# A change to a kernel

A Trainium2 kernel in raw Bass. Each change is traced through the code before it is run; then its result is given, and at the end why.

## The inputs

From the reference program:

~~~python
D_MODEL = 2048
BATCH = 1
SEQ = 256
DEPTH = 2
N_MIXERS = 4
EPS = 1e-6
SSM_D_INNER = 2 * D_MODEL
SSM_HEAD_DIM = 64
SSM_N_HEADS = SSM_D_INNER // SSM_HEAD_DIM
SSM_N_GROUPS = 8
SSM_HEADS_PER_GROUP = SSM_N_HEADS // SSM_N_GROUPS
SSM_D_STATE = 128
SSM_CONV = 4
SSM_CHUNK = 128
SSM_CONV_DIM = SSM_D_INNER + 2 * SSM_N_GROUPS * SSM_D_STATE
SSM_IN_DIM = SSM_D_INNER + SSM_CONV_DIM + SSM_N_HEADS
NSA_N_HEADS = 16
NSA_HEAD_DIM = D_MODEL // NSA_N_HEADS
NSA_KV_GROUPS = 4
NSA_HEADS_PER_GROUP = NSA_N_HEADS // NSA_KV_GROUPS
NSA_KV_DIM = NSA_KV_GROUPS * NSA_HEAD_DIM
NSA_CMP_STRIDE = 16
NSA_CMP_BLOCK = 2 * NSA_CMP_STRIDE
NSA_CMP_HIDDEN = 256
NSA_SEL_BLOCK = 64
NSA_TOP_N = 16
NSA_WINDOW = 512
NSA_Q_BLOCK = 32
NSA_IN_DIM = NSA_N_HEADS * NSA_HEAD_DIM + 6 * NSA_KV_DIM + 3 * NSA_N_HEADS
NSA_FORCE = 1e4
GDN_QK_HEADS = 16
GDN_V_HEADS = 32
GDN_HEAD_DIM = 128
GDN_KEY_DIM = GDN_QK_HEADS * GDN_HEAD_DIM
GDN_VAL_DIM = GDN_V_HEADS * GDN_HEAD_DIM
GDN_CONV = 4
~~~

The reference program's inputs, by name, type and shape:

~~~text
x: float32 [1, 256, 2048]
mix_norm: float32 [2, 2048]
ffn_norm: float32 [2, 2048]
ssm_w_in: float32 [1, 2048, 10304]
ssm_conv_w: float32 [1, 4, 6144]
ssm_conv_b: float32 [1, 6144]
ssm_dt_bias: float32 [1, 64]
ssm_a_log: float32 [1, 64]
ssm_d: float32 [1, 64]
ssm_norm: float32 [1, 4096]
ssm_w_out: float32 [1, 4096, 2048]
nsa_w_in: float32 [1, 2048, 5168]
nsa_q_norm: float32 [1, 128]
nsa_k_norm: float32 [1, 128]
nsa_cmp_pos: float32 [1, 32, 128]
nsa_cmp_k_w1: float32 [1, 4096, 256]
nsa_cmp_k_w2: float32 [1, 256, 128]
nsa_cmp_v_w1: float32 [1, 4096, 256]
nsa_cmp_v_w2: float32 [1, 256, 128]
nsa_w_out: float32 [1, 2048, 2048]
gdn_w_in: float32 [0, 2048, 12352]
gdn_conv_w: float32 [0, 4, 8192]
gdn_a_log: float32 [0, 32]
gdn_dt_bias: float32 [0, 32]
gdn_norm: float32 [0, 128]
gdn_w_out: float32 [0, 4096, 2048]
sgu_w_in: float32 [0, 2048, 8192]
sgu_norm: float32 [0, 4096]
sgu_w_s: float32 [0, 16, 128, 128]
sgu_b_s: float32 [0, 16, 128]
sgu_w_out: float32 [0, 4096, 2048]
ffn_w_gu: float32 [2, 2048, 11264]
ffn_conv_w: float32 [2, 3, 5632]
ffn_conv_b: float32 [2, 5632]
ffn_w_down: float32 [2, 5632, 2048]
~~~

## The kernel

This version passes the check below. Parts that the changes do not touch are left out, as marked.

~~~python
from contextlib import ExitStack
import numpy as np
import concourse.bass as bass
from concourse import mybir
P = 128
T = 256
L = 128
D_TILES = 2048 // P
RING = 4
UNIT = 8
WARM = 16
EPS = 1e-6
# ... lines 13 to 16 left out
HEADS = GROUPS * GH
S_TILES = XT_G * GROUPS
FFN_TILES = 5632 // P
KVG = 4
HPG = 4
NCMP = T // 16 - 1
CMP_L = 32
CMP_N = 2 * KVG * NCMP
KVS_ORDER = [0, 1, 2, 3, 8, 9, 10, 11, 4, 5, 6, 7, 12, 13, 14, 15]
CMP_GAPS = [3, 4, 5, 5, 6, 7, 8, 8, 9, 10, 11, 11, 12, 13, 14, 14]
# ... lines 27 to 32 stand in the diff
ALU = mybir.AluOpType
AX = mybir.AxisListType
UNITS_OF = {16: [8, 8], 32: [8, 8, 8, 8], 44: [8, 7, 7, 8, 7, 7]}
CONST = {}
# ... lines 37 to 44 left out
class Phase:
    def __init__(self, before, blocks, tiles, dram, first_tile=0, per_body=2, banks=None, together=1, first_banks=None):
        self.unit0 = before.unit0 + before.units if before else 0
        self.tile0 = before.tile0 + before.tiles if before else 0
        self.blocks, self.tiles, self.dram, self.first = blocks, tiles, dram, first_tile
# ... lines 50 to 62 left out
    def plan(self, i):
        return self.first_order if isinstance(i, int) and i == 0 else self.order
    def ends(self, i):
        return {v: k for v, (k, c) in enumerate(self.plan(i)) if c == len(self.cuts) - 1}
class Woven(Phase):
    def __init__(self, before, blocks, tiles, dram, tile_order, gaps, inner):
        super().__init__(before, blocks, tiles, dram, 0, tiles)
        self.tile_order, self.inner = tile_order, inner
        self.order, at = [], 0
        for k in range(tiles):
            self.order += [(k, 0), (k, 1)]
            for _ in range(gaps.count(k)):
                self.order.append((None, at))
                at += 1
# ... lines 77 to 82 left out
    def source(self, v):
        k, c = self.order[v]
        n = UNIT * P
        if k is None:
            part = slice(c % 8 * n // 2, (c % 8 + 1) * n // 2)
            return self.inner[c // 8 * 2:c // 8 * 2 + 2, :, part].rearrange("m p n -> p m n")
        return self.dram[self.tile_order[k], :, c * n:(c + 1) * n]
def trunk(nc, x_in, consts_in, head_in, w_ssm_in, w_ssm_out, w_gu0, w_gu1, w_down0, w_down1, w_nsa_in,
# ... lines 91 to 106 left out
    ctx = ExitStack()
    with ctx:
        def sb(name, shape, dt=F32, on=None):
            return (on or ctx).enter_context(nc.sbuf_tensor(name, shape, dt))
        def sem(name):
            return ctx.enter_context(nc.semaphore(name))
# ... lines 113 to 119 left out
        ident = sb("ident", [P, P])
# ... lines 121 to 154 left out
        with ExitStack() as st:
            with ExitStack() as st2:
                cin = [sb(f"cin{i}", [P, CMP_L * CMP_N], F32R, st2) for i in range(2)]
            o_nsa = sb("o_nsa", [P, D_TILES, 2 * T], F32R, st)
            kv = sb("kv", [P, 24, T], F32, st)
            q = sb("q", [P, D_TILES, T], F32, st)
            chid = sb("chid", [P, 4, KVG * NCMP], F32, st)
            w2 = sb("w2", [P, 4, P], F32, st)
            kvt = sb("kvt", [P, KVG, 4, P], F32, st)
# ... lines 164 to 175 stand in the diff
            nm = sb("nm", [P, HPG, 6], F32, st)
            den = sb("den", [P, HPG, 6], F32, st)
            cf = sb("cf", [P, HPG, 6], F32, st)
            cin_f = [q[:, 8 * i:8 * i + 8].rearrange("p a t -> p (a t)")[:, 0:CMP_L * KVG * NCMP].rearrange(
                "p (l g n) -> p l g n", l=CMP_L, g=KVG) for i in range(2)]
            ksq = [q[:, 2 * n:2 * n + 2].rearrange("p a t -> p (a t)") for n in range(4)]
            kcsq = q[:, 8, 0:KVG * NCMP]
            halves = [q[0:CMP_N, 9 + i] for i in range(2)]
            fold = sb("fold", [P, KVG * NCMP], F32, st)
            krs = sb("krs", [P, 4 * KVG], F32, st)
            kdiag = q[:, 0:8].rearrange("p a t -> p (a t)").rearrange("p (n k) -> p n k", k=L)
            keys = [kc[:, 0:2, NCMP:], kc[:, 2:4, NCMP:], kv[:, 16:18], kv[:, 18:20]]
            krc = sb("krc", [P, KVG * NCMP], F32, st)
            q_st, qsq = q[:, 0:HPG], q[:, HPG:2 * HPG]
# ... lines 190 to 196 stand in the diff
            return ps[p.banks[k % len(p.banks)]]
        cum_dram = nc.dram_tensor("cum_scratch", (HEADS, T), F32, kind="Internal").ap()
        raw_landed = [sem(f"raw_landed{i}") for i in range(RING)]
# ... lines 200 to 229 left out
        h_formed, hid_rounded, hid_ready = sem("h_formed"), sem("hid_rounded"), sem("hid_ready")
        w2_landed, cin_formed, cin_rounded, cin_ready = sem("w2_landed"), sem("cin_formed"), sem("cin_rounded"), sem("cin_ready")
# ... lines 232 to 237 stand in the diff
        gexp_ready, gsig_step, gt_done, gt_ready = sem("gexp_ready"), sem("gsig_step"), sem("gt_done"), sem("gt_ready")
        qsq_ready, qss_done, qstd_ready, rq_step = sem("qsq_ready"), sem("qss_done"), sem("qstd_ready"), sem("rq_step")
        floor_set, mask_zero, mask_ready = sem("floor_set"), sem("mask_zero"), sem("mask_ready")
        cmp_masked, cmp_max = sem("cmp_masked"), sem("cmp_max")
        staged, scores_done, masked, nm_ready, exp_done = sem("staged"), sem("scores_done"), sem("masked"), sem("nm_ready"), sem("exp_done")
        den_step, cf_ready, probs_ready, turned_p, pt0_ready = sem("den_step"), sem("cf_ready"), sem("probs_ready"), sem("turned_p"), sem("pt0_ready")
        o_done, pt1_ready, o_rounded, o_ready = sem("o_done"), sem("pt1_ready"), sem("o_rounded"), sem("o_ready")
# ... lines 245 to 261 left out
        def norm_weight(n, m):
            at = CONST["ffn_norm" if n % 2 else "mix_norm"] + n // 2 * D_TILES
            return cst[:, bass.ds(m + at, 1)]
        EARLY_UNITS, LATE_UNITS = [0, 1, 4, 7], [4, 5, 6, 7]
        def is_body(i, n):
            return isinstance(i, int) and i == n
        OPENING = [(0, 0), (1, 0), (0, 1), (1, 1)]
        def q_bodies(eng, body, attend):
            body(0)
            body(1)
            with eng.Fori(2, KVG) as g:
                body(g)
            for v in range(8):
                attend(KVG - 1, v)
        block = ctx.enter_context(nc.Block())
        @block.sync
        def _(sp):
            def load(p):
                def body(i):
                    for v in range(p.body):
                        w = p.unit0 + v + i * p.body
                        slot = (p.unit0 + v) % RING
                        if not isinstance(w, int) or w >= RING:
# ... lines 285 to 290 left out
                        if is_body(w, 1) or is_body(w, 2):
# ... lines 292 to 307 left out
        def _(act):
# ... lines 309 to 311 left out
            def round_unit(c, n, i=0, step=0):
# ... lines 313 to 318 left out
                act.activation(w_hi[:, slot, 0:n * P], raw[:, slot, 0:n * P], ACT.Copy).then_inc(unit_rounded, 1)
            def take_cross(p, i, k, n=T):
# ... lines 321 to 325 left out
                act.activation(cross[:, (p.tile0 + k) % 2, 0:n], bank(p, i, k)[:, n:2 * n], ACT.Copy).then_inc(cross_copied, 1)
# ... lines 327 to 339 left out
            for k in range(4):
                act.wait_ge(xy_ready, k + 1)
                act.activation(xn[:, 4 * k:4 * k + 4, 0:T], xy[k][:], ACT.Copy).then_inc(xn_rounded, 1)
# ... lines 343 to 354 left out
            def conv_first(p, g, k, c):
# ... lines 356 to 358 left out
                act.activation(cv[:], xpad[:, 3:3 + T], ACT.Identity, scale=cst[:, bass.ds(n * 4 + (CONST["ssm_conv_w"] + 3), 1)],
                               bias=cst[:, bass.ds(n + CONST["ssm_conv_b"], 1)]).then_inc(conv_begun, 1)
# ... lines 361 to 372 left out
            def scan_sbt(g):
                act.wait_ge(turned, g + 1)
                act.activation(sbt[:], ps[4][:, 0:3 * L], ACT.Copy).then_inc(sbt_ready, 1)
# ... lines 376 to 385 left out
            def scan_state(g):
                act.wait_ge(state_done, g + 1)
                act.activation(xw[:], ps[4][:], ACT.Copy).then_inc(state_ready, 1)
# ... lines 389 to 394 left out
            def scan_round(g):
                act.wait_ge(yn_ready, g + 1)
                act.activation(y_ssm[:, bass.ds(g * XT_G, XT_G), 0:T], yz[:], ACT.Copy).then_inc(y_rounded, 1)
            def ssm_body(g, nxt, scan=True):
                p = ph["ssm"]
                for v in range(p.body):
# ... lines 401 to 416 left out
                    elif v == 10:
                        act.wait_ge(cum_ready, 2)
                        act.activation(wcum[0:HEADS, 6], wcum[0:HEADS, 5], ACT.Copy, scale=-1.0).then_inc(ncum_ready, 1)
                        act.activation(wcum[0:HEADS, 7, 0], wcum[0:HEADS, 5, 0], ACT.Exp, scale=-1.0,
                                       bias=wcum[0:HEADS, 5, 0, L - 1:L]).then_inc(wend_ready, 1)
                    elif v == 14:
                        act.wait_ge(tk_formed, 1)
                        act.activation(tk[:], ps[3][:, 0:5 * HEADS].rearrange("p (a h) -> p a h", a=5), ACT.Copy).then_inc(tk_ready, 1)
# ... lines 425 to 438 left out
            def weighted(n, m, p):
                act.wait_ge(tile_out, p.tile0 + 1 + m)
                act.activation(xn[:, bass.ds(m, 1), 0:T], resid[:, bass.ds(m, 1)], ACT.Copy, scale=norm_weight(n, m)).then_inc(xn_rounded, 1)
# ... lines 442 to 457 left out
            def ffn(l, p_gu, p_down):
                def body(j, nxt):
                    jj = j + l * FFN_TILES
                    gate_at = 2 if is_body(j, 0) else 1
                    for v in range(4):
# ... lines 463 to 467 left out
                        if v == gate_at + 1:
                            act.wait_ge(tile_out, p_gu.tile0 + 1 + 2 * j)
                            act.wait_ge(gate_act, jj)
                            act.activation(gcv[:], gpad[:, 2:2 + T], ACT.Identity,
                                           scale=cst[:, bass.ds(j * 3 + (CONST["ffn_conv_w"] + 3 * l * FFN_TILES + 2), 1)],
                                           bias=cst[:, bass.ds(j + (CONST["ffn_conv_b"] + l * FFN_TILES), 1)]).then_inc(gconv_begun, 1)
# ... lines 474 to 477 left out
                        if v == 3:
                            take_cross(p_gu, j, 1)
                            act.wait_ge(h_formed, jj + 1)
                            act.activation(hid[:, bass.ds(j, 1), 0:T], up[:].rearrange("p (o t) -> p o t", o=1), ACT.Copy).then_inc(hid_rounded, 1)
# ... lines 482 to 485 left out
            def plain_tiles(p, body_extra=None):
                def body(i, nxt):
                    for v in range(p.body):
                        round_unit(p.unit0 + RING + v, nxt[v], i, p.body)
                        if v == 2 and p is ph["kvc"] and is_body(i, 0):
# ... lines 491 to 499 left out
            def cin_round(i):
                act.wait_ge(cin_formed, i + 1)
                act.activation(cin[i][:, 0:CMP_L * CMP_N].rearrange("p (l n) -> p l n", l=CMP_L)[:, :, 0:KVG * NCMP],
                               cin_f[i].rearrange("p l g n -> p l (g n)"), ACT.Copy).then_inc(cin_rounded, 1)
# ... lines 504 to 507 left out
            def key_std():
                act.wait_ge(kss_done, 1)
                act.activation(krs[:], ps[6][:, 0:4 * KVG], ACT.Sqrt, scale=1.0 / P, bias=eps[:, 0:1]).then_inc(kstd_ready, 1)
            def cmp_copy(i):
                act.wait_ge(unit_used, p.unit0 + p.inner_at[8 * i + 7] + 1)
                act.wait_ge(cin_ready, 2)
                act.activation(halves[i], ps[7][0:CMP_N, 0:T], ACT.Copy).then_inc(cmp_copied, 1)
# ... lines 515 to 518 left out
            def values_turned(g):
                act.wait_ge(vt_done, g + 1)
                act.activation(kvt[:, g].rearrange("p a d -> p (a d)"), ps[2 + g][:], ACT.Copy).then_inc(vt_ready, 1)
# ... lines 522 to 535 left out
            def exps(G, h):
                u = h % 3
                act.wait_ge(nm_ready, G * HPG + (h + 1))
                for b in range(3):
                    for c in range(2):
                        rows = prc[:, u, c, 0:NCMP] if b == 0 else prs[u][:, b - 1, 0:L] if c == 0 else prs[u][:, b - 1, L:3 * L]
                        last = act.activation(rows, rows, ACT.Exp, scale=rq[:, c, h:h + 1],
                                              bias=nm[:, h, 2 * b + c:2 * b + c + 1], accum_out=den[:, h, 2 * b + c:2 * b + c + 1])
                last.then_inc(exp_done, 1)
# ... lines 545 to 554 stand in the diff
                    act.wait_ge(qss_done, G + 1)
                    act.wait_ge(exp_done, HPG * G)
                    act.activation(rq[:], ps[6][:, 0:2 * HPG].rearrange("p (c h) -> p c h", c=2), ACT.Sqrt,
                                   bias=eps[:, 1:2]).then_inc(qstd_ready, 1)
                if 3 <= v <= 6:
# ... lines 560 to 572 stand in the diff
                    if not is_body(g, 0):
                        attend(g - 1, v)
                    elif v == 0:
# ... lines 576 to 580 left out
                    elif v == 2:
                        values_turned(3)
                        act.wait_ge(kcmp_done, 1)
                        act.activation(kcsq, ps[6][:, 0:KVG * NCMP], ACT.Square).then_inc(ksq_ready, 1)
                    elif v == 4:
                        act.wait_ge(kss_done, 2)
# ... lines 587 to 592 stand in the diff
            q_bodies(act, q_body, last_attend)
            out_tiles(ph["nsa_out"], 3)
            ffn(1, ph["gu1"], ph["down1"])
        @block.tensor
        def _(pe):
            def gemm_unit(p, i, v, x, n=T):
                k, cut = p.plan(i)[v]
                k0, slot = sum(p.cuts[:cut]), (p.unit0 + v) % RING
# ... lines 601 to 603 left out
                if p.first_banks and is_body(i, 1):
                    pe.wait_ge(tile_out, p.tile0)
                elif cut == 0 and not (p.first_banks and is_body(i, 0)) and (not isinstance(i, int) or t + i * p.per_body >= before):
# ... lines 607 to 609 left out
            def blocks(acc, x, kbs, slot, n_blocks, n=T, quarters=False):
                for b, kb in enumerate(kbs):
                    cols = slice(b * P, (b + 1) * P)
# ... lines 613 to 615 left out
                    mm = pe.matmul(acc[:, 0:2 * n], w_hi[:, slot, cols], x[:, kb, 0:2 * n], start=False, stop=(kb == n_blocks - 1),
                                   skip_group_check=True)
                mm.then_inc(unit_used, 1)
            def cmp_unit(p, v, u):
# ... lines 620 to 625 left out
                for b in range(4):
                    l = u % 8 * 4 + b
                    rows = cin[i][:, l * CMP_N:(l + 1) * CMP_N]
                    hi, lo = (w[:, slot].rearrange("p (m n) -> p m n", m=2)[:, :, b * P:(b + 1) * P] for w in (w_hi, w_lo))
                    pe.matmul(acc, rows, hi, start=(l == 0), stop=False)
                    mm = pe.matmul(acc, rows, lo, start=False, stop=(l == CMP_L - 1))
                mm.then_inc(unit_used, 1)
            def cmp_fold(i):
# ... lines 634 to 637 left out
                for f in range(2):
                    mm = pe.matmul(ps[FOLD_BANK[i]][:, f * KVG * NCMP:(f + 1) * KVG * NCMP], halves[i][:, f * P:(f + 1) * P],
                                   fold[0:CMP_N], start=True, stop=True)
                mm.then_inc(cmp_folded, 1)
# ... lines 642 to 662 left out
            for c in range(4):
                pe.wait_ge(xsq_ready, c + 1)
                for m in range(4):
                    mm = pe.matmul(ps[2][:, 0:T], ones[:], xsq[c][:, m], start=(c + m == 0), stop=(c + m == 6))
            mm.then_inc(ssum_done, 1)
# ... lines 668 to 674 left out
            def turn_dt():
                pe.wait_ge(ncum_ready, 1)
                pe.wait_ge(wend_ready, 1)
                for a, src in enumerate((wcum[0:HEADS, 4, 0], wcum[0:HEADS, 4, 1], wcum[0:HEADS, 6, 0], wcum[0:HEADS, 6, 1],
                                         wcum[0:HEADS, 7, 0])):
                    mm = pe.transpose(ps[3][:, a * HEADS:(a + 1) * HEADS], src, ident[0:HEADS, 0:HEADS])
                mm.then_inc(tk_formed, 1)
            def scan_turn(g):
# ... lines 683 to 687 left out
                for c in range(2):
                    cut = slice(c * L, (c + 1) * L)
# ... lines 690 to 692 left out
                pe.transpose(ps[4][:, 2 * L:3 * L], bc[:, 0, 0:L], ident[:]).then_inc(turned, 1)
# ... lines 694 to 697 left out
            def scan_y(g):
# ... lines 699 to 701 left out
                for h in range(GH):
# ... lines 703 to 706 left out
                    mm = pe.matmul(y[:, L:T], xw[:, xh], cex[:, h], start=False, stop=True)
                mm.then_inc(y_done, 1)
# ... lines 709 to 754 left out
            def key_sums():
                pe.wait_ge(ksq_ready, 4)
                for a in range(4 * KVG):
                    mm = pe.matmul(ps[6][:, a:a + 1], ksq[a // 4][:, (a % 4) * L:(a % 4 + 1) * L], ones[:, 0:1], start=True, stop=True)
                mm.then_inc(kss_done, 1)
# ... lines 760 to 764 left out
            def turn_values(g):
                pe.wait_ge(tile_out, ph["kvs"].tile0 + 12 + g + 1)
                pe.wait_ge(k_ready, g + 1)
                for a in range(4):
                    tile = (12, 20)[a // 2] + g
                    mm = pe.transpose(ps[2 + g][:, a * P:(a + 1) * P], kv[:, tile, (a % 2) * L:(a % 2 + 1) * L], ident[:])
                mm.then_inc(vt_done, 1)
# ... lines 772 to 782 left out
            def compressed():
                pe.wait_ge(w2_landed, 16)
                pe.wait_ge(chid_ready, 2)
                for m in range(2):
                    mm = pe.matmul(ps[6][:, 0:KVG * NCMP], w2[:, m], chid[:, m], start=(m == 0), stop=(m == 1))
                mm.then_inc(kcmp_done, 1)
                for g in range(KVG):
                    for m in range(2):
                        mm = pe.matmul(ps[7][0:NCMP, g * P:(g + 1) * P], chid[:, 2 + m, g * NCMP:(g + 1) * NCMP], w2[:, 2 + m],
                                       start=(m == 0), stop=(m == 1))
                mm.then_inc(vcmp_done, 1)
            def turn_gates():
                pe.wait_ge(gexp_ready, 1)
                pe.wait_ge(vcmp_out, 1)
                for c in range(2):
                    mm = pe.transpose(ps[7][:, c * 48:(c + 1) * 48], gate[0:48, c * L:(c + 1) * L], ident[0:48, 0:48])
                mm.then_inc(gt_done, 1)
            kvf, kcf = kv[:].rearrange("p a t -> p (a t)"), kc[:].rearrange("p g n -> p (g n)")
            def query_sums(G):
                pe.wait_ge(qsq_ready, HPG * (G + 1))
                pe.wait_ge(pt0_ready, HPG * G)
                for h in range(HPG):
                    for c in range(2):
                        a = c * HPG + h
                        mm = pe.matmul(ps[6][:, a:a + 1], qsq[:, h, c * L:(c + 1) * L], ones[:, 0:1], start=True, stop=True)
                mm.then_inc(qss_done, 1)
            def scores(G, h):
                pe.wait_ge(masked, G * HPG + h)
                pe.wait_ge(tile_out, ph["q"].tile0 + (h + 1) + G * HPG)
                n = NCMP + L
                pe.matmul(ps[2][:, 0:n], q_st[:, h, 0:L], kcf[:, bass.ds(G * (NCMP + T), n)], start=True, stop=True)
                pe.matmul(ps[2][:, n:n + NCMP + T], q_st[:, h, L:T], kcf[:, bass.ds(G * (NCMP + T), NCMP + T)], start=True, stop=True)
                pe.matmul(ps[3][:, 0:L], q_st[:, h, 0:L], kvf[:, bass.ds((G + 16) * T, L)], start=True, stop=True)
                mm = pe.matmul(ps[3][:, L:3 * L], q_st[:, h, L:T], kvf[:, bass.ds((G + 16) * T, T)], start=True, stop=True)
                mm.then_inc(scores_done, 1)
            def turn_probs(G, h):
                u = h % 3
                pe.wait_ge(probs_ready, G * HPG + (h + 1))
                pe.wait_ge(pt0_ready, G * HPG + h)
# ... lines 822 to 842 stand in the diff
                if v < 4:
                    scores(G, v)
                if v == 0:
# ... lines 846 to 848 left out
            def q_body(g):
                if is_body(g, 1):
                    pe.wait_ge(k_ready, 5)
                for v in range(ph["q"].body):
                    gemm_unit(ph["q"], g, v, xn)
                    if not is_body(g, 0):
# ... lines 855 to 861 left out
                    elif v == 3:
                        pe.wait_ge(ksq_ready, 5)
                        pe.matmul(ps[6][:, P:P + KVG * NCMP], ones[:], kcsq, start=True, stop=True).then_inc(kss_done, 1)
                    elif v == 5:
                        turn_gates()
            def last_attend(G, v):
                attend(G, v)
                if v == 0:
                    pe.wait_ge(o_ready, UNIT)
                if v == EARLY_UNITS[2]:
                    pe.wait_ge(masked, D_TILES)
                if v in EARLY_UNITS:
                    gemm_unit(ph["nsa_out"], 0, EARLY_UNITS.index(v), o_nsa)
            q_bodies(pe, q_body, last_attend)
            pe.wait_ge(o_ready, D_TILES)
            for v in range(RING, ph["nsa_out"].body):
                gemm_unit(ph["nsa_out"], 0, v, o_nsa)
            spacer(4, kv[:, 16])
            gemm(ph["nsa_out"], o_nsa, first=1)
            ffn(1, ph["gu1"], ph["down1"])
        @block.vector
        def _(dve):
            TT, TS, STT = dve.tensor_tensor, dve.tensor_scalar, dve.scalar_tensor_tensor
            def split_unit(c, n, i=0, step=0):
# ... lines 886 to 889 left out
                TT(w_lo[:, slot, 0:n * P], raw[:, slot, 0:n * P], w_hi[:, slot, 0:n * P].bitcast(F32), ALU.subtract).then_inc(unit_split, 1)
            def tile_sum(p, i, k, dst, n=T):
                dve.wait_ge(cross_copied, p.tile0 + k + 1 + i * p.per_body)
                summed = TT(dst, bank(p, i, k)[:, 0:n], cross[:, (p.tile0 + k) % 2, 0:n], ALU.add)
                if p.tile0 in SCALED:
                    summed.then_inc(raw_sum, 1)
                    dve.wait_ge(raw_sum, SCALED[p.tile0] + k + 1 + i * p.per_body)
                    TT(dst, dst, rstd[:] if len(dst.shape) == 2 else rstd[:].unsqueeze(1), ALU.mult).then_inc(tile_out, 1)
# ... lines 898 to 906 left out
            def scaled(k):
                TT(xy[k][:], xg[k][:], rstd[:].unsqueeze(1).broadcast_to([P, 4, T]), ALU.mult).then_inc(xy_ready, 1)
            def rest(k):
                dve.wait_ge(xn_rounded, k + 1)
                TT(xn[:, 4 * k:4 * k + 4, T:2 * T], xy[k][:], xn[:, 4 * k:4 * k + 4, 0:T].bitcast(F32), ALU.subtract).then_inc(xn_ready, 1)
# ... lines 912 to 967 left out
            def conv_tap_of(g, k, j):
# ... lines 969 to 973 left out
                STT(cv[:], xpad[:, j:j + T], cst[:, bass.ds(n * 4 + (CONST["ssm_conv_w"] + j), 1)], cv[:], ALU.mult, ALU.add).then_inc(conv_tap, 1)
            def per_head(a, g):
                return tk[:, a, bass.ds(g * GH, GH)].unsqueeze(2).broadcast_to([P, GH, HD])
            def scan_xdt(g):
# ... lines 978 to 984 left out
                TT(xw[:].rearrange("p (h d) -> p h d", h=GH), xdt[:, 0].rearrange("p (h d) -> p h d", h=GH), per_head(4, g), ALU.mult).then_inc(xw_ready, 1)
# ... lines 986 to 991 left out
            def scan_yz(g):
# ... lines 993 to 1000 left out
                TT(yz[:], yz[:], sz[:], ALU.mult).then_inc(yz_step, 1)
# ... lines 1002 to 1008 left out
            def scan_rest(g):
                dve.wait_ge(y_rounded, g + 1)
                TT(y_ssm[:, bass.ds(g * XT_G, XT_G), T:2 * T], yz[:], y_ssm[:, bass.ds(g * XT_G, XT_G), 0:T].bitcast(F32), ALU.subtract).then_inc(y_ready, 1)
# ... lines 1012 to 1044 left out
            def weighted_rest(n, m):
                flat = lambda a: a.rearrange("p o t -> p (o t)")
                dve.wait_ge(xn_rounded, XN_READY[n] - D_TILES + 1 + m)
                STT(flat(xn[:, bass.ds(m, 1), T:2 * T]), flat(resid[:, bass.ds(m, 1)]), norm_weight(n, m),
                    flat(xn[:, bass.ds(m, 1), 0:T]).bitcast(F32), ALU.mult, ALU.subtract).then_inc(xn_ready, 1)
            def out_tiles(p, n):
                def body(i, nxt):
                    for v in range(p.body):
# ... lines 1053 to 1060 left out
                        if v in p.ends(i):
# ... lines 1062 to 1064 left out
                            row = resid[:, bass.ds(m, 1)].rearrange("p o t -> p (o t)")
                            dve.wait_ge(cross_copied, p.tile0 + k + 1 + i * p.per_body)
                            TT(row, row, cross[:, t], ALU.add).then_inc(resid_step, 1)
                            dve.wait_ge(resid_step, RESID[p.tile0] + k + 1 + i * p.per_body)
                            TT(row, bank(p, i, k)[:, 0:T], row, ALU.add).then_inc(tile_out, 1)
# ... lines 1070 to 1073 left out
            def ffn(l, p_gu, p_down):
                dve.memset(gpad[:, 0:2], 0.0).then_inc(gpad_set, 1)
                dve.wait_ge(gpad_set, l + 1)
                def body(j, nxt):
                    jj = j + l * FFN_TILES
                    gate_at = 2 if is_body(j, 0) else 1
                    for v in range(4):
# ... lines 1081 to 1093 left out
                        if v == 3:
# ... lines 1095 to 1098 left out
                            TT(up[:], up[:], gact[:], ALU.mult).then_inc(h_formed, 1)
                            dve.wait_ge(hid_rounded, jj + 1)
                            row = hid[:, bass.ds(j, 1)].rearrange("p o t -> p (o t)")
                            TT(row[:, T:2 * T], up[:], row[:, 0:T].bitcast(F32), ALU.subtract).then_inc(hid_ready, 1)
# ... lines 1103 to 1106 left out
            def plain_tiles(p, dst):
                def body(i, nxt):
                    for v in range(p.body):
                        split_unit(p.unit0 + RING + v, nxt[v], i, p.body)
                        if v == 2 and p is ph["kvc"] and is_body(i, 0):
# ... lines 1112 to 1115 left out
            plain_tiles(ph["kvc"], lambda m: kv[:, bass.ds(m, 1)].rearrange("p o t -> p (o t)"))
            plain_tiles(ph["gates"], lambda m: gate[:])
            TT(kqn[:], col("k_norm"), col("q_norm"), ALU.mult).then_inc(kqn_ready, 1)
            def cin_form(i, g):
                dve.wait_ge(tile_out, ph["kvc"].tile0 + 8)
                for half in range(2):
                    a = CONST["pos"] + 16 * half
                    last = TT(cin_f[i][:, 16 * half:16 * half + 16, g],
                              kv[:, 4 * i + g].rearrange("p (n l) -> p l n", l=16)[:, :, half:half + NCMP],
                              cst[:, a:a + 16].unsqueeze(2).broadcast_to([P, 16, NCMP]), ALU.add)
                if g == KVG - 1:
                    last.then_inc(cin_formed, 1)
            def cin_rest(i):
                n = KVG * NCMP
                both = cin[i][:, 0:CMP_L * CMP_N].rearrange("p (l n) -> p l n", l=CMP_L)
                dve.wait_ge(cin_rounded, i + 1)
                TT(both[:, :, n:2 * n], cin_f[i].rearrange("p l g n -> p l (g n)"), both[:, :, 0:n].bitcast(F32), ALU.subtract).then_inc(cin_ready, 1)
# ... lines 1133 to 1140 left out
            def key_diagonals(half):
                a = slice(2 * KVG * half, 2 * KVG * (half + 1))
                TT(kdiag[:, a], ident[:].unsqueeze(1).broadcast_to([P, 2 * KVG, L]), krs[:, a].unsqueeze(2).broadcast_to([P, 2 * KVG, L]),
                   ALU.mult).then_inc(kdiag_ready, 1)
            p = ph["kvs"]
            for v in range(p.body):
                split_unit(p.unit0 + RING + v, UNIT)
                if v in p.ends(0):
                    k = p.ends(0)[v]
                    tile_sum(p, 0, k, kc[:, KVS_ORDER[k], NCMP:] if KVS_ORDER[k] < KVG else kv[:, 8 + KVS_ORDER[k]])
# ... lines 1151 to 1162 left out
            def mask(G, h):
                u = h % 3
                dve.wait_ge(scores_done, G * HPG + (h + 1))
                dve.wait_ge(turned_p, G * HPG + h // 3)
                TT(prc[:, u, :, 0:NCMP], ps[2][:, 0:2 * (NCMP + L)].rearrange("p (c n) -> p c n", c=2)[:, :, 0:NCMP], mskc[:], ALU.add).then_inc(cmp_masked, 1)
                for b in range(2):
                    for c, cut in enumerate((slice(0, L), slice(L, 3 * L))):
                        at = cut.start + (0 if b else (c + 1) * NCMP)
                        last = dve.tensor_tensor_reduce(prs[u][:, b, cut], ps[2 + b][:, at:at + (c + 1) * L], msk[:, cut], 1.0, NEG,
# ... lines 1172 to 1178 stand in the diff
                    dve.wait_ge(qstd_ready, G + 1)
                    dve.reciprocal(rq[:], rq[:]).then_inc(rq_step, 1)
                dve.wait_ge(rq_step, G + 1)
                STT(nm[:, h].rearrange("p (b c) -> p b c", b=3), mx[:, h].rearrange("p (b c) -> p b c", b=3), -1.0,
                    rq[:, :, h:h + 1].rearrange("p c o -> p o c").broadcast_to([P, 3, 2]), ALU.mult, ALU.mult).then_inc(nm_ready, 1)
            def normalise(G, h):
                u = h % 3
                H = G * HPG + h
# ... lines 1187 to 1191 left out
                TT(cf[:, h].rearrange("p (b c) -> p b c", b=3), den[:, h].rearrange("p (b c) -> p b c", b=3),
                   gate_t[:].rearrange("p c (b h) -> p b c h", b=3)[:, :, :, bass.ds(H, 1)].rearrange("p b c o -> p b (c o)"),
# ... lines 1194 to 1196 left out
                TT(prc[:, u, :, 0:NCMP], prc[:, u, :, 0:NCMP], cf[:, h, 0:2].unsqueeze(2).broadcast_to([P, 2, NCMP]), ALU.mult)
                for c, cut in enumerate((slice(0, L), slice(L, 3 * L))):
                    rows = prs[u][:, :, cut]
                    last = TT(rows, rows, by_c[:, 1:3, c:c + 1].broadcast_to([P, 2, (c + 1) * L]), ALU.mult)
# ... lines 1201 to 1212 stand in the diff
                if v < 4:
# ... lines 1214 to 1226 stand in the diff
                            dve.wait_ge(kbc_done, 4)
                        else:
                            dve.wait_ge(scores_done, (g - 1) * HPG + (v // 2 + 1))
                        tile_sum(p, g, v // 2, q_st[:, v // 2])
                    if not is_body(g, 0):
# ... lines 1232 to 1238 stand in the diff
                        dve.wait_ge(krs_ready, 2)
                        by_group = [a.rearrange("p (g n) -> p g n", g=KVG) for a in (ps[6][:, 0:KVG * NCMP], krc[:])]
                        STT(kc[:, :, 0:NCMP], by_group[0], kqn[:], by_group[1], ALU.mult, ALU.mult).then_inc(k_ready, 1)
                    elif v == 6:
# ... lines 1243 to 1245 left out
                        dve.reciprocal(gate_t[:], gate_t[:]).then_inc(gt_ready, 1)
                        dve.wait_ge(mask_ready, 1)
                        dve.wait_ge(gt_ready, 1)
# ... lines 1249 to 1254 stand in the diff
            q_bodies(dve, q_body, last_attend)
            out_tiles(ph["nsa_out"], 3)
            ffn(1, ph["gu1"], ph["down1"])
        @block.gpsimd
        def _(pool):
            pool.memset(ones[:], 1.0).then_inc(ones_set, 1)
            pool.memset(ident[:], 0.0).then_inc(ident_zero, 1)
            pool.wait_ge(ident_zero, 1)
            pool.affine_select(out=ident[:], in_=ident[:], compare_op=ALU.not_equal, fill=1.0, base=0, pattern=[[-1, P]],
                               channel_multiplier=1).then_inc(ident_set, 1)
            def stream_squares(n, p):
                def ready(m):
                    pool.wait_ge(tile_out, p.tile0 + 1 + m)
                def add(m):
                    ready(m)
                    row = resid[:, bass.ds(m, 1)].rearrange("p o t -> p (o t)")
                    pool.wait_ge(ssq_step, D_TILES * (n - 1) + m)
                    pool.tensor_tensor(psq[:], row, row, ALU.mult).then_inc(sq_formed, 1)
# ... lines 1273 to 1287 left out
            def scan(g):
                pool.wait_ge(y_done, g)
                pool.dma_start(wcum[:].rearrange("p h c l -> p h (c l)"), cum_dram[bass.ds(g * GH, GH), :].partition_broadcast(P)).then_inc(cum_landed, 16)
                pool.dma_start(cex[:], cum_dram[bass.ds(g * GH, GH), L:T].partition_broadcast(P)).then_inc(cum_landed, 16)
                if not is_body(g, 0):
# ... lines 1293 to 1296 left out
                pool.tensor_tensor(yz[:], xf[:], cst[:, bass.ds(g * XT_G + CONST["ssm_d"], XT_G)].unsqueeze(2).broadcast_to([P, XT_G, T]),
# ... lines 1298 to 1319 left out
            pool.affine_select(out=fold[:], in_=fold[:], compare_op=ALU.not_equal, fill=1.0, base=0, pattern=[[-1, KVG * NCMP]],
                               channel_multiplier=1).then_inc(fold_half, 1)
            pool.wait_ge(fold_half, 1)
            pool.affine_select(out=fold[:], in_=fold[:], compare_op=ALU.not_equal, fill=1.0, base=-KVG * NCMP, pattern=[[-1, KVG * NCMP]],
                               channel_multiplier=1).then_inc(fold_set, 1)
            pool.wait_ge(kbc_done, 4)
            def stage(G):
                pool.wait_ge(o_done, G * HPG)
                pool.tensor_copy(v_st, kvt[:, bass.ds(G, 1)].rearrange("p o a d -> p (o a d)"))
                pool.tensor_copy(vcs[:], vcn[:, bass.ds(G, 1)].rearrange("p o d -> p (o d)")).then_inc(staged, 1)
            def query_squares(g):
                for h in range(HPG):
# ... lines 1332 to 1339 stand in the diff
            with pool.Fori(2, KVG) as g:
                stage(g - 1)
                query_squares(g)
            stage(KVG - 1)
# ... lines 1344 to 1352 left out
def kernel(**inputs):
# ... lines 1354 to 1361 left out
    for g in range(GROUPS):
        xs = slice(x_at + g * XT_G * P, x_at + (g + 1) * XT_G * P)
# ... lines 1364 to 1403 left out
~~~

## The check

Each version is built for the chip and then run in the instruction-level simulator with its race detector on. The run must end, and the outputs must be finite and agree with the reference within bounds. A version can fail by a data race, a semaphore race, a deadlock, NaN or inf, wrong values, a read of memory that it has not written, or a refusal by the build. The simulator fills memory that was never written with NaN and refuses most reads of bytes that still belong to an earlier tile. The race detector takes semaphore waits and drains, with what follows from them, as order. Queue order serves between TensorE's matmuls and transposes, except in the row-tile case below; on another engine it does not order a compute instruction's write after an earlier compute instruction's read, whatever the distance. It also counts as data races, when nothing orders them, two engines on one PSUM bank and 32-partition quadrant, reads included; two matmuls from different row tiles of one tiling mode into one bank and quadrant; and two Pool instructions in which different Q7 cores both read or both write the same 16 partitions, the cores being counted from each operand's start partition. A wait on an engine's compute instruction covers its earlier compute instructions. Most reads of SBUF or PSUM bytes last written under another tensor's name are refused, padding included.

## Change 1, to the kernel above

~~~diff
--- before.py
+++ after.py
@@ -27,6 +27,7 @@
 FOLD_BANK = [2, 6]
 NEG = -1e30
 FLOOR = -1e20
+ROWS = 32
 F32 = mybir.dt.float32
 F32R = mybir.dt.float32r
 ACT = mybir.ActivationFunctionType
@@ -164,12 +165,12 @@
             gate = sb("gate", [P, T], F32, st)
             gate_t = sb("gate_t", [P, 2, 48], F32, st)
             kc = sb("kc", [P, KVG, NCMP + T], F32, st)
-            vcn = sb("vcn", [NCMP, KVG, P], F32, st)
-            vcs = sb("vcs", [NCMP, P], F32, st)
+            vcn = sb("vcn", [ROWS + NCMP, KVG, P], F32, st)
+            vcs = sb("vcs", [ROWS + NCMP, P], F32, st)
             rq = sb("rq", [P, 2, HPG], F32, st)
             kqn = sb("kqn", [P, 1], F32, st)
             pr2 = sb("pr2", [P, 2, 2, 3 * L], F32, st)
-            prc = sb("prc", [P, 3, 2, NCMP + 1], F32, st)
+            prc = sb("prc", [P, 3, 2, ROWS], F32, st)
             msk = sb("msk", [P, 3 * L], F32, st)
             mskc = sb("mskc", [P, 2, NCMP], F32, st)
             mx = sb("mx", [P, HPG, 6], F32, st)
@@ -190,7 +191,10 @@
             prs = [pr2[:, 0], pr2[:, 1], q[:, 13:16].rearrange("p a t -> p (a t)").rearrange("p (b n) -> p b n", b=2)]
             pts = [kv[:, 8:12].rearrange("p (b a) t -> p b (a t)", b=2), q[:, 9:13].rearrange("p (b a) t -> p b (a t)", b=2)]
             v_st = kv[:, 6:8].rearrange("p a t -> p (a t)")
-        ps = [ctx.enter_context(nc.psum_tensor(f"ps{i}", [P, 2 * T], F32)) for i in range(8)]
+        ps = [ctx.enter_context(nc.psum_tensor(f"ps{i}", [P, 2 * T], F32)) for i in range(4)]
+        po = ctx.enter_context(nc.psum_tensor("po", [P, 2, 2 * T], F32))
+        ps += [po[:, 0], po[:, 1]]
+        ps += [ctx.enter_context(nc.psum_tensor(f"ps{i}", [P, 2 * T], F32)) for i in (6, 7)]
         def bank(p, i, k):
             if p.first_banks and isinstance(i, int) and i == 0:
                 return ps[p.first_banks[k]]
@@ -232,6 +236,7 @@
         chid_ready, cmp_copied, cmp_folded = sem("chid_ready"), sem("cmp_copied"), sem("cmp_folded")
         fold_zero, fold_half, fold_set = sem("fold_zero"), sem("fold_half"), sem("fold_set")
         kcmp_done, vcmp_done, kcmp_out, vcmp_out = sem("kcmp_done"), sem("vcmp_done"), sem("kcmp_out"), sem("vcmp_out")
+        vcmp_moved, vcn_zero = sem("vcmp_moved"), sem("vcn_zero")
         kdiag_ready, kbc_done = sem("kdiag_ready"), sem("kbc_done")
         ksq_ready, kss_done, kstd_ready, krs_ready, k_ready = sem("ksq_ready"), sem("kss_done"), sem("kstd_ready"), sem("krs_ready"), sem("k_ready")
         kqn_ready, vt_done, vt_ready = sem("kqn_ready"), sem("vt_done"), sem("vt_ready")
@@ -545,10 +550,10 @@
             def pt0_copy(G, h):
                 act.wait_ge(turned_p, G * HPG + (h + 1))
                 act.activation(pts[h % 2][:, 0, 0:3 * L], ps[6][:, 0:3 * L], ACT.Copy)
-                act.activation(pts[h % 2][0:NCMP, 0, 3 * L:4 * L], ps[6][0:NCMP, 3 * L:4 * L], ACT.Copy).then_inc(pt0_ready, 1)
+                act.activation(pts[h % 2][0:ROWS + NCMP, 0, 3 * L:4 * L], ps[6][0:ROWS + NCMP, 3 * L:4 * L], ACT.Copy).then_inc(pt0_ready, 1)
             def o_round(G, h):
                 act.wait_ge(o_done, G * HPG + (h + 1))
-                act.activation(o_nsa[:, bass.ds(G * HPG + h, 1), 0:T], ps[4 + h % 2][:, 0:T].rearrange("p (o t) -> p o t", o=1),
+                act.activation(o_nsa[:, bass.ds(G * HPG + h, 1), 0:T].rearrange("p o (c l) -> p (o c) l", c=2), po[:, :, h % 2 * L:(h % 2 + 1) * L],
                                ACT.Copy).then_inc(o_rounded, 1)
             def attend(G, v):
                 if v == 0:
@@ -560,13 +565,16 @@
                     pt0_copy(G, v - 3)
                 if 1 <= v <= 4:
                     exps(G, v - 1)
+                if v == 7:
+                    o_round(G, 3)
+            def take_output(G, v):
                 if v >= 5:
                     o_round(G, v - 5)
-                if v == 7:
-                    o_round(G, 3)
             def q_body(g):
                 p = ph["q"]
                 for v in range(p.body):
+                    if not is_body(g, 0):
+                        take_output(g - 1, v)
                     round_unit(p.unit0 + RING + v, UNIT, g, p.body)
                     if v % 2:
                         take_cross(p, g, v // 2)
@@ -587,6 +595,7 @@
                         act.activation(krc[:], ps[6][:, P:P + KVG * NCMP], ACT.Sqrt, scale=1.0 / P,
                                        bias=eps[:, 0:1]).then_inc(kstd_ready, 1)
             def last_attend(G, v):
+                take_output(G, v)
                 attend(G, v)
                 if v in LATE_UNITS:
                     round_unit(ph["nsa_out"].unit0 + RING + LATE_UNITS.index(v), UNIT)
@@ -822,21 +831,24 @@
                 pe.wait_ge(pt1_ready, G * HPG + h)
                 for b in range(2):
                     for a in range(3):
-                        pe.transpose(ps[6 + b][:, a * L:(a + 1) * L], prs[u][:, b, a * L:(a + 1) * L], ident[:])
-                    mm = pe.transpose(ps[6 + b][0:NCMP, 3 * L:4 * L], prc[:, u, b, 0:NCMP], ident[:])
+                        mm = pe.transpose(ps[6 + b][:, a * L:(a + 1) * L], prs[u][:, b, a * L:(a + 1) * L], ident[:])
+                    if b == 0:
+                        pe.transpose(ps[6][0:ROWS + NCMP, 3 * L:4 * L], prc[:, u].rearrange("p c n -> p (c n)")[:, 0:ROWS + NCMP], ident[:])
                 mm.then_inc(turned_p, 1)
             def outputs(G, h):
-                o, pth = ps[4 + h % 2], pts[h % 2]
+                o, pth = po[:, :, h % 2 * L:(h % 2 + 1) * L], pts[h % 2]
                 pe.wait_ge(staged, G + 1)
                 pe.wait_ge(pt0_ready, G * HPG + (h + 1))
                 pe.wait_ge(pt1_ready, G * HPG + (h + 1))
-                if not isinstance(G, int) or G * HPG + h >= 2:
-                    pe.wait_ge(o_ready, G * HPG + (h - 1))
+                if not isinstance(G, int) or G * HPG + h >= 1:
+                    pe.wait_ge(o_ready, G * HPG + h)
                 for b in range(2):
-                    pe.matmul(o[:, 0:T], v_st[:, 2 * b * P:(2 * b + 1) * P], pth[:, b, 0:T], start=(b == 0), stop=False)
-                    pe.matmul(o[:, L:T], v_st[:, (2 * b + 1) * P:(2 * b + 2) * P], pth[:, b, T:3 * L], start=False, stop=False)
-                pe.matmul(o[:, 0:T].rearrange("p (c l) -> p c l", c=2), vcs[:], pth[0:NCMP, :, 3 * L:4 * L], start=False,
-                          stop=True).then_inc(o_done, 1)
+                    for c, a, cut in ((0, 0, slice(0, L)), (1, 0, slice(L, T)), (1, 1, slice(T, 3 * L))):
+                        pe.matmul(o[:, c], v_st[:, (2 * b + a) * P:(2 * b + a + 1) * P], pth[:, b, cut], start=(a + b == 0), stop=False)
+                for c in range(2):
+                    at = slice(c * ROWS, c * ROWS + NCMP)
+                    mm = pe.matmul(o[:, c], vcs[at], pth[at, 0, 3 * L:4 * L], start=False, stop=True)
+                mm.then_inc(o_done, 1)
             def attend(G, v):
                 if 3 <= v <= 6:
                     turn_probs(G, v - 3)
@@ -1172,7 +1184,7 @@
                                                         ALU.add, ALU.max, mx[:, h, 2 * b + 2 + c:2 * b + 3 + c])
                 last.then_inc(masked, 1)
                 dve.wait_ge(cmp_masked, G * HPG + (h + 1))
-                dve.tensor_reduce(mx[:, h, 0:2], prc[:, u], AX.X, ALU.max).then_inc(cmp_max, 1)
+                dve.tensor_reduce(mx[:, h, 0:2], prc[:, u, :, 0:NCMP + 1], AX.X, ALU.max).then_inc(cmp_max, 1)
                 dve.wait_ge(cmp_max, G * HPG + (h + 1))
                 dve.wait_ge(masked, G * HPG + (h + 1))
                 if h == 0:
@@ -1201,12 +1213,12 @@
                 last.then_inc(probs_ready, 1)
             def pt1_copy(G, h):
                 dve.wait_ge(turned_p, G * HPG + (h + 1))
-                dve.tensor_copy(pts[h % 2][:, 1, 0:3 * L], ps[7][:, 0:3 * L])
-                dve.tensor_copy(pts[h % 2][0:NCMP, 1, 3 * L:4 * L], ps[7][0:NCMP, 3 * L:4 * L]).then_inc(pt1_ready, 1)
+                dve.tensor_copy(pts[h % 2][:, 1, 0:3 * L], ps[7][:, 0:3 * L]).then_inc(pt1_ready, 1)
             def o_rest(G, h):
                 dve.wait_ge(o_rounded, G * HPG + (h + 1))
                 row = o_nsa[:, bass.ds(G * HPG + h, 1)].rearrange("p o t -> p (o t)")
-                TT(row[:, T:2 * T], ps[4 + h % 2][:, 0:T], row[:, 0:T].bitcast(F32), ALU.subtract).then_inc(o_ready, 1)
+                lo, hi = (row[:, a:a + T].rearrange("p (c l) -> p c l", c=2) for a in (T, 0))
+                TT(lo, po[:, :, h % 2 * L:(h % 2 + 1) * L], hi.bitcast(F32), ALU.subtract).then_inc(o_ready, 1)
             def attend(G, v):
                 if 3 <= v <= 6:
                     pt1_copy(G, v - 3)
@@ -1214,13 +1226,16 @@
                     mask(G, v)
                 if 1 <= v <= 4:
                     normalise(G, v - 1)
+                if v == 7:
+                    o_rest(G, 3)
+            def take_output(G, v):
                 if v >= 5:
                     o_rest(G, v - 5)
-                if v == 7:
-                    o_rest(G, 3)
             def q_body(g):
                 p = ph["q"]
                 for v in range(p.body):
+                    if not is_body(g, 0):
+                        take_output(g - 1, v)
                     split_unit(p.unit0 + RING + v, UNIT, g, p.body)
                     if v % 2:
                         if is_body(g, 0):
@@ -1232,7 +1247,8 @@
                         attend(g - 1, v)
                     elif v == 3:
                         dve.wait_ge(vcmp_done, 1)
-                        dve.tensor_copy(vcn[:].rearrange("p g d -> p (g d)"), ps[7][0:NCMP, :]).then_inc(vcmp_out, 1)
+                        dve.wait_ge(vcn_zero, 1)
+                        dve.tensor_copy(vcn[0:NCMP].rearrange("p g d -> p (g d)"), ps[7][0:NCMP, :]).then_inc(vcmp_out, 1)
                     elif v == 5:
                         dve.wait_ge(kstd_ready, 2)
                         dve.reciprocal(krc[:], krc[:]).then_inc(krs_ready, 1)
@@ -1249,6 +1265,7 @@
                         dve.memset(prc[:], FLOOR).then_inc(floor_set, 1)
                         dve.wait_ge(floor_set, 1)
             def last_attend(G, v):
+                take_output(G, v)
                 attend(G, v)
                 if v in LATE_UNITS:
                     split_unit(ph["nsa_out"].unit0 + RING + LATE_UNITS.index(v), UNIT)
@@ -1332,8 +1349,11 @@
                     pool.wait_ge(tile_out, ph["q"].tile0 + (h + 1) + g * HPG)
                     pool.wait_ge(qss_done, g)
                     pool.tensor_tensor(qsq[:, h], q_st[:, h], q_st[:, h], ALU.mult).then_inc(qsq_ready, 1)
+            pool.memset(vcn[:], 0.0).then_inc(vcn_zero, 1)
             query_squares(0)
             pool.wait_ge(vcmp_out, 1)
+            pool.dma_start(vcn[ROWS:ROWS + NCMP], vcn[0:NCMP]).then_inc(vcmp_moved, 16)
+            pool.wait_ge(vcmp_moved, 16)
             pool.wait_ge(vt_ready, 4)
             stage(0)
             query_squares(1)
~~~

### Trace

1. Hunks in order.
- Constant `ROWS = 32`.
- `vcn` and `vcs` grow from 15 to 47 partitions. `prc` inner width goes from 16 to 32.
- PSUM: ps4 and ps5 become one two-bank tensor `po`, with `ps[4]` and `ps[5]` as views of it.
- Semaphores `vcmp_moved` and `vcn_zero`.
- ACT: `pt0_copy` takes 47 rows. `o_round` reads both banks of `po`. `take_output` is split out of `attend`, and is called before `round_unit` in `q_body` and first in `last_attend`.
- PE: one transpose for both compressed halves into ps6, none into ps7. `outputs` uses bank 4 for c=0 and bank 5 for c=1, with heads alternating by columns. The `o_ready` wait becomes H (H = 4G+h).
- DVE: the reduce keeps 16 columns, `pt1_copy` loses one copy, `o_rest` takes two banks, `take_output` is split out, and the `vcn` copy waits for `vcn_zero`.
- Pool: memset of `vcn`, and a DMA from rows 0–14 to rows 32–46.

2. Space and PSUM layout. Partition counts do not change bytes per partition. `prc` grows from 3·2·16·4 = 384 to 768 bytes, so growth is 384 bytes; the total cannot be formed because many allocations are left out. PSUM is 4 + 2 + 2 = 8 banks. `po` is 2·512·4 = 4096 bytes, so `po[:, 0]` and `po[:, 1]` are one whole bank each. Uses such as `ps[4][:, 0:3 * L]` slice a view, and all writes to those banks now carry the one name `po`. Two semaphores are added; the full list is not printed, so the count stays open.

3. `vcn` bytes: who writes 47 rows before `stage` reads them? `pool.memset(vcn[:], 0.0)` covers all. DVE waits `vcn_zero` 1, writes rows 0–14 and raises `vcmp_out`. Pool waits `vcmp_out`, issues the DMA, and waits `vcmp_moved` 16. The memset is ordered before the DMA write through DVE's wait. The DMA source is ordered by `vcmp_out`, and `stage(0)` comes after the full 16 count, which the Trainium skill says is what shows that all the data landed. One DMA uses that semaphore. Pool compute operands here start at partition 0, so the copies and memset split over the same cores.

4. Could the memset wait form a cycle? It follows `pool.wait_ge(kbc_done, 4)` and precedes `query_squares(0)`, so it waits for no q tile. DVE itself waits `kbc_done` 4 at v=1 of body 0, before v=3. No cycle. Newly touched partitions 15–46 may have had earlier owners; `kbc_done` follows the whole key-diagonal chain of ACT, DVE and PE work. `cin` takes 2·15360 = 30720 bytes, inside the 32768 of `o_nsa`, so it does not reach `vcn` if the two stacks start alike.

5. `prc` padding. `dve.memset(prc[:], FLOOR)` writes all 32 columns. Mask, exps and normalise touch 0:15, so column 15 remains -1e20, and the reduce over `0:NCMP + 1` sees 16 columns as before. The flattened view gives c=0 at columns 0–14 and c=1 at 32–46. The transpose output is 47 rows in ps6 columns 384–511. Rows 15–31 hold the finite floor; each output row comes from its own column, so nothing mixes. ACT copies exactly the 47 written rows.

6. `turned_p`. For b=0 there are three transposes and the `prc` one, then three for b=1; `mm` ends as the last b=1 transpose and increments once. PE matmuls complete in program order, so mask's wait on `turned_p` covers the `prc` read. ps7's last quarter is no longer written and `pt1_copy` no longer reads it.

7. `outputs` arithmetic. Triples (c, a, cut): (0,0,0:128), (1,0,128:256), (1,1,256:384). These pair with value tiles 2b+a and match the transposed blocks. Start is true only at a=b=0: once for c=0 in bank 4 and once for c=1 in bank 5. Does the start of head 1 damage head 0 in the other columns? The skill's PSUM page says `first_mm` clears bits, not data, over the bank; head 0 is already closed, so its data stays. Two groups open together lie in different banks.

8. The compressed product: for c=1 both `vcs[32:47]` and `pth[32:47, 0, 384:512]` start at partition 32, a legal row tile with K=15. c=0 is on row tile 0. Do the two row tiles meet in one bank? c=0 writes bank 4 only and c=1 bank 5 only, for every head. Before each small matmul in its bank stand full 128-row matmuls, which occupy the same rows as either tile and are another tiling mode. The next head's full matmuls are behind `o_ready`. The conflict closes by the bank assignment.

9. Bank conflicts with readers. Heads now share both banks, so PE writing head H must wait until head H-1 is wholly read. `pe.wait_ge(o_ready, G * HPG + h)` is met after H `o_rest` instructions. Each follows `o_rounded`, so ACT has finished too. G=0, h=0 skips the wait; there, `staged` follows `vt_ready` 4, which covers ACT's reads of ps4 and ps5 by `values_turned`. ACT reads head H after `o_done`, itself after `o_ready` H, so DVE is done with H-1. DVE reads after `o_rounded`.

10. Does the stricter wait deadlock? The lines that call `outputs` in PE's `attend` (846–848) are left out; ACT's old `v - 5` fits a call for head v-4 at v. Under that:
- PE v=4 issues head 0, needing pt copies of ACT and DVE v=3.
- ACT and DVE v=5 begin with `take_output` head 0.
- PE v=5 head 1 waits for that, and `gemm_unit` v=5 needs rounding of iteration 1.
- v=6 takes head 1 and v=7 head 2.
- PE v=7 head 3 waits for head 2, taken at the start of v=7, before `round_unit`.
- `o_round(G, 3)` and `o_rest(G, 3)` end v=7.

Head 0 of the next group waits 4G, already met. No cycle.

11. The last group. `round_unit` for late unit 3 at v=7 needs the slot freed by PE's early unit 3 at v=7, which stands after `outputs` of head 3. That needs `o_ready` of head 2. In `last_attend`, `take_output(G, v)` precedes both `attend` and `round_unit`, so the head is released first. Late units 0–2 wait for PE v=0, 1, 4, all earlier. The banks of nsa_out are left out; the wait `masked, D_TILES` at the third early unit fits the score banks, not 4 and 5.

12. Shapes of `o_round` and `o_rest`. The o_nsa slice becomes [128, 2, 128], with a size-1 dim merged as in `flat(xn[:, bass.ds(m, 1), T:2 * T])`. The input is `po` [128, 2, 128] over two banks; the skill's advanced page says TRN2 may read several PSUM banks in one instruction. DVE has one PSUM input only. `pts` reuse: `pt0_copy` of H follows `turned_p`, which follows `outputs` H-2 in PE order, so the 47 rows are free.

13. Weighing. No fault follows from the printed lines. Remaining doubt lies in the unseen call position, the semaphore total and the banks of nsa_out. The riskiest new access is PE writing a head into banks 4 and 5 just after the previous head's readers; it closes at `pe.wait_ge(o_ready, G * HPG + h)`, with `take_output` moved early enough to satisfy it. The forecast is a pass.

Verdict before the run: it passes the check (chance of passing: 83 in 100).

### Result

The version passed the check. It also gave the right result on a Trainium2 chip.

## Why change 1 passed

A near version failed with a data race:

~~~text
PsumBankConflict: PSUM bank conflict (core 0): PE WRITE(ps4) and the earlier PE WRITE(ps4) both use PSUM bank 4, partitions 0-31, and nothing orders them: the earlier instruction is PE instruction #9440 and engine PE is only synchronized with PE instructions through #9408. PSUM collision: two Tensor Engine matmuls from different row tiles (stationary operands at SBUF partitions 0 and 32, tiling mode 32x128) write the same PSUM bank quadrant (partitions 0-127 and 0-127) without ordering. The PE array runs different row tiles of one tiling mode concurrently; on trn2 this is NRT error 1004 (PSUM_COLLISION) at 4 or more fp32 columns per matmul and silently wrong sums at 1-2 columns.
[cut]
~~~

From that version to this one (the hunks that bear on the fault; 6 others are left out):

~~~diff
--- before.py
+++ after.py
@@ -192,5 +192,8 @@
             pts = [kv[:, 8:12].rearrange("p (b a) t -> p b (a t)", b=2), q[:, 9:13].rearrange("p (b a) t -> p b (a t)", b=2)]
             v_st = kv[:, 6:8].rearrange("p a t -> p (a t)")
-        ps = [ctx.enter_context(nc.psum_tensor(f"ps{i}", [P, 2 * T], F32)) for i in range(8)]
+        ps = [ctx.enter_context(nc.psum_tensor(f"ps{i}", [P, 2 * T], F32)) for i in range(4)]
+        po = ctx.enter_context(nc.psum_tensor("po", [P, 2, 2 * T], F32))
+        ps += [po[:, 0], po[:, 1]]
+        ps += [ctx.enter_context(nc.psum_tensor(f"ps{i}", [P, 2 * T], F32)) for i in (6, 7)]
         def bank(p, i, k):
             if p.first_banks and isinstance(i, int) and i == 0:
@@ -830,16 +837,16 @@
                 mm.then_inc(turned_p, 1)
             def outputs(G, h):
-                o, pth = ps[4 + h % 2], pts[h % 2]
+                o, pth = po[:, :, h % 2 * L:(h % 2 + 1) * L], pts[h % 2]
                 pe.wait_ge(staged, G + 1)
                 pe.wait_ge(pt0_ready, G * HPG + (h + 1))
                 pe.wait_ge(pt1_ready, G * HPG + (h + 1))
-                if not isinstance(G, int) or G * HPG + h >= 2:
-                    pe.wait_ge(o_ready, G * HPG + (h - 1))
+                if not isinstance(G, int) or G * HPG + h >= 1:
+                    pe.wait_ge(o_ready, G * HPG + h)
                 for b in range(2):
-                    pe.matmul(o[:, 0:T], v_st[:, 2 * b * P:(2 * b + 1) * P], pth[:, b, 0:T], start=(b == 0), stop=False)
-                    pe.matmul(o[:, L:T], v_st[:, (2 * b + 1) * P:(2 * b + 2) * P], pth[:, b, T:3 * L], start=False, stop=False)
+                    for c, a, cut in ((0, 0, slice(0, L)), (1, 0, slice(L, T)), (1, 1, slice(T, 3 * L))):
+                        pe.matmul(o[:, c], v_st[:, (2 * b + a) * P:(2 * b + a + 1) * P], pth[:, b, cut], start=(a + b == 0), stop=False)
                 for c in range(2):
                     at = slice(c * ROWS, c * ROWS + NCMP)
-                    mm = pe.matmul(o[:, c * L:(c + 1) * L], vcs[at], pth[at, 0, 3 * L:4 * L], start=False, stop=(c == 1))
+                    mm = pe.matmul(o[:, c], vcs[at], pth[at, 0, 3 * L:4 * L], start=False, stop=True)
                 mm.then_inc(o_done, 1)
             def attend(G, v):
~~~

The place where this could most easily break is the pair of compressed matmuls in `outputs`. Their stationary operands `vcs[at]` start at partitions 0 and 32, so they sit on different row tiles.

The rule comes from the message and from the PSUM and TensorE pages. Matmuls from different row tiles of one tiling mode may run together, so queue order does not keep them apart in one bank and quadrant.

The near version wrote `o[:, c * L:(c + 1) * L]` with `o` being `ps[4 + h % 2]`, so both halves fell in one bank. Its message names partitions 0 and 32, mode 32x128 and `ps4`. The pair is likely these two matmuls of one even head, since nothing waits between them.

Here `po` spans two banks and `pe.matmul(o[:, c], vcs[at], ...)` sends row tile 0 to bank 4 and row tile 32 to bank 5, for every head. The price is that consecutive heads share both banks; `pe.wait_ge(o_ready, G * HPG + h)` holds head H until head H-1 has been read. The chip run also gave the right result. A chip run of the near version is not shown; the PSUM page calls this collision a real hardware error.

The trace in hindsight. Step 8 decided it: it asked whether "the two row tiles meet in one bank" and closed that by c=0 going to bank 4 and c=1 to bank 5. Step 9 then closed the sharing of both banks by successive heads.



Step 10 guessed where `outputs` is called, which is left out, and said so. Step 11 rested partly on the left-out banks of nsa_out, and step 2 left the semaphore total open. The pass settles that the kernel builds, ends and is race-free in the simulator with those lines as they are; it does not print them.

To carry over. If the outputs are then moved so that successive tiles share banks, check that the writer waits for the previous tile's last reader.
